# A change to a kernel

A Trainium2 kernel in raw Bass. Each change is traced through the code before it is run; then its result is given, and at the end why.

## The inputs

From the reference program:

~~~python
D_MODEL = 1024
BATCH = 1
SEQ = 1024
DEPTH = 1
DEC_BATCH = 8
DEC_SEQ = 8
PAST_LEN = 1024
PAGE_SIZE = 128
HEAD_DIM = 64
HEADS_PER_GROUP = 4
GROUPS = ((128, 1), (512, 4), (2048, 16))
N_GROUPS = 3
N_ATT_HEADS = N_GROUPS * HEADS_PER_GROUP
ATT_W = N_ATT_HEADS * HEAD_DIM
ATT_OUT_W = HEADS_PER_GROUP * HEAD_DIM
CONV_W = D_MODEL // 2
CONV_K = 3
D_FF = 4 * D_MODEL
N_BUCKETS = 32
MAX_DISTANCE = 2048
BLOCK = 128
EPS = 1e-6
SCALE = HEAD_DIM ** -0.5
SPLITS = (ATT_W, ATT_W, ATT_W, CONV_W, CONV_W, CONV_W, D_MODEL, D_MODEL)
PROJ_W = 3 * ATT_W + 3 * CONV_W + 2 * D_MODEL
kernel_name = "hybrid_dilated_attn_gated_conv_step"
_drawn_inputs = setup_inputs
def setup_inputs(seed: int = 0) -> dict:
    key = jax.random.key(seed)
    ks = jax.random.split(key, 20)
    f32 = jnp.float32
    n = lambda k, shape, s: jax.random.normal(k, shape, f32) * s
    wb = [min(win, PAST_LEN) for win, _ in GROUPS]
    return {
        "x_prompt": n(ks[0], (BATCH, SEQ, D_MODEL), 1.0),
        "x_sample": n(ks[1], (DEC_BATCH, DEC_SEQ, D_MODEL), 1.0),
        "cache_kv_g0": n(ks[2], (DEPTH, DEC_BATCH, wb[0], 2, HEADS_PER_GROUP, HEAD_DIM), 1.0),
        "cache_kv_g1": n(ks[3], (DEPTH, DEC_BATCH, wb[1], 2, HEADS_PER_GROUP, HEAD_DIM), 1.0),
        "cache_kv_g2": n(ks[4], (DEPTH, DEC_BATCH, wb[2], 2, HEADS_PER_GROUP, HEAD_DIM), 1.0),
        "state_conv": n(ks[5], (DEPTH, DEC_BATCH, CONV_K - 1, CONV_W), 1.0),
        "w_in": n(ks[6], (DEPTH, D_MODEL, PROJ_W), D_MODEL ** -0.5),
        "w_att_out": n(ks[7], (DEPTH, ATT_OUT_W, D_MODEL), ATT_OUT_W ** -0.5),
        "w_conv_out": n(ks[8], (DEPTH, CONV_W, D_MODEL), CONV_W ** -0.5),
        "w_o": n(ks[9], (DEPTH, D_MODEL, D_MODEL), D_MODEL ** -0.5),
        "conv_w": n(ks[10], (DEPTH, CONV_K, CONV_W), CONV_K ** -0.5),
        "conv_b": n(ks[11], (DEPTH, CONV_W), 0.02),
        "rel_bias": n(ks[12], (N_BUCKETS, N_ATT_HEADS), 0.5),
        "norm_mix": 1.0 + n(ks[13], (DEPTH, D_MODEL), 0.05),
        "norm_mlp": 1.0 + n(ks[14], (DEPTH, D_MODEL), 0.05),
        "w_ff1": n(ks[15], (DEPTH, D_MODEL, D_FF), D_MODEL ** -0.5),
        "w_ff2": n(ks[16], (DEPTH, D_FF, D_MODEL), D_FF ** -0.5),
        "norm_final": 1.0 + n(ks[17], (D_MODEL,), 0.05),
    }
def setup_inputs(seed=0):
    import zlib
    import numpy as np
    out = dict(_drawn_inputs(seed))
    spreads = {}
    factors = {'conv_b': 5.296}
    for name, (base, spread) in spreads.items():
        noise = np.random.default_rng([zlib.crc32(name.encode()), seed]).standard_normal(out[name].shape)
        drawn = base * np.exp(spread * noise) if base else spread * noise
        out[name] = __import__('jax').numpy.asarray(drawn.astype(out[name].dtype))
    for name, factor in factors.items():
        out[name] = (out[name] * factor).astype(out[name].dtype)
    return out
~~~

## The kernel

This version passes the check below. Parts that the changes do not touch are left out, as marked.

~~~python
from contextlib import ExitStack
import numpy as np
import concourse.bass as bass
from concourse import mybir
F32 = mybir.dt.float32
F32R = mybir.dt.float32r
ACT = mybir.ActivationFunctionType
ALU = mybir.AluOpType
AX_X = mybir.AxisListType.X
ds = bass.ds
P = 128
D = 1024
KD = D // P
SEQ = 1024
NB_S, T_S = 8, 8
SAMP = NB_S * T_S
TOK = SEQ + SAMP
TILES = 9
GROUPS = ((128, 1), (512, 4), (2048, 16))
NG, NH, HD = 3, 4, 64
ATT_W = NG * NH * HD
GW = NH * HD
CONV_W = 512
FC = CONV_W // P
D_FF = 4096
N_BUCKETS, MAX_DISTANCE = 32, 2048
EPS = 1e-6
SCALE = HD ** -0.5
NEG = -1e30
# ... lines 30 to 35 stand in the diff
S_QKV, S_PROMPT, S_SAMPLE, S_GATE, S_MIX, S_OUT, S_MLP, S_END = 0, 18, 30, 46, 54, 62, 70, 134
def bucket(dist):
    n = np.asarray(dist)
    exact = N_BUCKETS // 2
    large = exact + (np.log(np.maximum(n, 1) / exact) / np.log(MAX_DISTANCE / exact)
                     * (N_BUCKETS - exact)).astype(np.int32)
    return np.where(n < exact, n, np.minimum(large, N_BUCKETS - 1))
def bias_selector():
    sel = np.zeros((N_BUCKETS + 1, NG, TABLE), np.float32)
    for g, (win, dil) in enumerate(GROUPS):
        for w in range(TABLE):
            rel = DIAG0 - w
            if 0 <= rel <= win // dil:
                sel[bucket(rel * dil), g, w] = 1.0
            else:
                sel[N_BUCKETS, g, w] = NEG
    return sel.reshape(N_BUCKETS + 1, NG * TABLE)
# ... lines 53 to 64 left out
class Step:
    def __init__(self, c, *terms):
        self.c, self.terms, self.p = c, terms, c % 2
        self.s, self.before = c, c // 2
        for factor, reg in terms:
            self.s = reg * factor + self.s
            self.before = reg * (factor // 2) + self.before
    def __add__(self, n):
        return Step(self.c + n, *self.terms)
def flat(ap):
    return ap.rearrange("p o t -> p (o t)")
def above_zero(value):
# ... lines 77 to 83 stand in the diff
def build(nc, x_p, x_s, ckv, state, w_in, w_att, w_conv, w_o, conv_w, conv_b, rel_bias, g_mix,
          g_mlp, w_ff1, w_ff2, g_fin, selector, identity, y_p, y_s, kvp, conv_p, kvs, conv_s):
    es = ExitStack()
    base = 16640
    at = lambda name, shape, off, dt=F32: nc.alloc_sbuf_tensor_at(name, list(shape), dt, offset=base + off)
    RA, RB, RC, RW, RD = 0, 69632, 139264, 174080, 198656
    xhi = at("xhi", [P, KD, TOK], RA, F32R)
    xlo = at("xlo", [P, KD, TOK], RA + 34816, F32R)
    mhi = at("mhi", [P, KD, TOK], RA, F32R)
    mlo = at("mlo", [P, KD, TOK], RA + 34816, F32R)
# ... lines 94 to 98 left out
    onehot = at("onehot", [N_BUCKETS + 1, NG * TABLE], RC)
    btab = at("btab", [12, NG * TABLE], RC + 4608)
    relb = at("relb", [N_BUCKETS + 1, 12], RC + 9216)
    rows = at("rows", [20, CONV_W], RC + 9280)
    grow = at("grow", [KD, P], RC + 11328)
    toe2 = at("toe2", [P, NH, P], RC + 11840)
    bhi = at("bhi", [P, FC, TOK], RC, F32R)
    blo = at("blo", [P, FC, TOK], RC + 17408, F32R)
    x2 = at("x2", [P, KD, TOK], RC)
    ident = at("ident", [P, P], RD)
    cT = at("cT", [P, FC * 20], RD + 512)
    g2c = at("g2c", [P, KD], RD + 832)
# ... lines 111 to 114 left out
    us = at("us", [P, NB_S, T_S + 2], RD + 2400)
    csb = at("csb", [P, FC, 18], RD + 2720)
    bias_s = at("bias_s", [32, 1176], RD + 3008)
    cst = at("cst", [18, CONV_W], RD + 7712)
    cO = at("cO", [P, 2, NG, P], RD + 7712)
    cC = at("cC", [P, 2, NG, P], RD + 10784)
# ... lines 121 to 125 left out
    xt = at("xt", [P, TILES, D], RB)
# ... lines 127 to 129 left out
    tm = [at(f"tm{p}", [P, TILES, P], RB + 53760 + 4608 * p) for p in range(2)]
# ... lines 131 to 137 left out
    U = at("U", [P, FC, TOK], RB + 47104)
    z = at("z", [P, TOK], RB + 64512)
    kvc = at("kvc", [P, TILES, 2 * GW], RB)
    kTs = at("kTs", [P, 2, TILES * P], RB + 18432)
# ... lines 142 to 145 left out
    kst = at("kst", [P, 6, T_S], RB + 34432)
    vn = at("vn", [NG * T_S, GW], RB + 34624)
# ... lines 148 to 154 left out
    xp = [at(f"xp{p}", [P, TILES, P], RB + 8192 + 4608 * p) for p in range(2)]
# ... lines 156 to 168 left out
    bank = [es.enter_context(nc.psum_tensor(f"bank{i}", [P, 512], F32)) for i in range(8)]
    scratch = lambda name, shape: nc.dram_tensor(name, shape, F32, kind="Internal").ap()
    d_T = scratch("d_T", [3, ATT_W, TOK])
    d_tm = scratch("d_tm", [2, NG, TILES, P, GW])
    d_bt = scratch("d_bt", [12, NG, TABLE])
    d_skew = scratch("d_skew", [12, P * TABLE])
    d_toe2 = scratch("d_toe2", [NH, P, P])
    d_O = scratch("d_O", [NG * NH, HD, SEQ])
    d_st = scratch("d_st", [NG * NH, 16, P])
    d_c = scratch("d_c", [NG, NH, 8, P])
    d_m = scratch("d_m", [KD, P, TOK])
    def sem(name):
        return es.enter_context(nc.semaphore(name))
# ... lines 182 to 188 stand in the diff
    x_sq, rs_d, rs_a = sem("x_squares"), sem("rstd_by_dve"), sem("rstd_root")
    x_scaled, x_pe, x_hi, x_lo = sem("x_scaled"), sem("x_turned"), sem("x_hi"), sem("x_lo")
    stg_a = sem("stage_prompt_tail")
    stg_st = [sem("stage_stored0"), sem("stage_stored1")]
    tm_pe, tm_a, tm_d = sem("token_major_turned"), sem("token_major_by_act"), sem("token_major_by_dve")
    tm_st = [sem("token_major_stored0"), sem("token_major_stored1")]
    u_in = [sem("unit_in0"), sem("unit_in1")]
    s_pe, s_d, s_a = sem("scores"), sem("scores_biased"), sem("scores_exp")
    pt_pe, pt_a, pt_d = sem("probs_turned"), sem("probs_by_act"), sem("probs_by_dve")
    pv_pe, o_a, o_d = sem("values"), sem("out_by_act"), sem("out_by_dve")
    o_st = [sem("out_stored0"), sem("out_stored1")]
    cs_d, cs_pe, cs_ev, cs_st = sem("state_gathered"), sem("state_turned"), sem("state_copied"), sem("state_stored")
    z_a, z_d, b_hi, b_lo = sem("z_first_term"), sem("z_terms"), sem("b_hi"), sem("b_lo")
    cf_in, cf_d, cf_a, cf_st = sem("stats_in"), sem("coef_by_dve"), sem("coef_exp"), sem("coef_stored")
    q_zero, k_in, q_in, v_in = sem("q_zeroed"), sem("sample_keys_in"), sem("sample_queries_in"), sem("sample_values_in")
    kt_pe, kt_a, kt_d = sem("keys_turned"), sem("keys_by_act"), sem("keys_by_dve")
    xq_pe, xq_d, xq_a, rl_d = sem("sample_scores"), sem("sample_biased"), sem("sample_exp"), sem("sample_sums")
    sv_pe, sn_d, so_pe, ats_a = sem("sample_values"), sem("sample_normed"), sem("sample_out_turned"), sem("sample_out")
    mb_d, m_st = sem("gated_convolution"), sem("gates_stored")
    cm_in, cm_d, at_hi, at_lo = sem("combine_in"), sem("combined"), sem("att_hi"), sem("att_lo")
    res_in, mix_in = [sem("residual_in0"), sem("residual_in1")], [sem(f"mix_in{j}") for j in range(KD)]
    res_pe, res_d = sem("residual_turned"), sem("residual_copied")
    mt_p, m_hi, m_lo = sem("mixed"), sem("m_hi"), sem("m_lo")
    sq_a, sqa_p, h_hi, h_lo = sem("x2_squares"), sem("squares_added"), sem("h_hi"), sem("h_lo")
    ones_p, n2_pe, r2_d = sem("ones_set"), sem("norm2_sum"), sem("norm2")
    f_rel, f_hi, f_lo, y_d = sem("relu"), sem("f_hi"), sem("f_lo"), sem("mlp_added")
    gf_in, one_p, yT_d, sqf_a, ssf_p = sem("g_final_in"), sem("one_set"), sem("y_weighted"), sem("y_squares"), sem("y_squares_added")
    yn_pe, yn_d, yr_a = sem("y_norms"), sem("y_rstd"), sem("y_root")
    yt_pe, yt_a, yt_d = sem("y_turned"), sem("y_normed_by_act"), sem("y_normed_by_dve")
    y_st = [sem(f"y_stored{i}") for i in range(3)]
# ... lines 219 to 256 left out
    def _(sp):
        def weights(src, nk, st_):
            if above_zero(st_.s - 1):
                sp.wait_ge(w_lo, st_.s - 1)
            sp.dma_start(wr[st_.p][:, 0:nk, :], src).then_inc(w_raw[st_.p], 16)
        for t in range(TILES):
            if t < 8:
                sp.dma_start(xt[:, t, :], x_p[0, t * P:(t + 1) * P, :]).then_inc(x_in[t], 16)
            else:
                sp.dma_start(xt[0:SAMP, 8, :], xs_dram).then_inc(x_in[t], 16)
            if t in (2, 5):
# ... lines 268 to 311 stand in the diff
            for k in range(6):
                weights(W_IN[:, :, ds(i * ATT_W + (ATT_W + k * P), P)], KD, Step(6 + k, (6, i)))
        def unit_weights(g, i, p):
            weights(W_IN[:, :, ds(i * (2 * P) + (prompt_col[g] + p * P), P)], KD, Step(S_PROMPT + 4 * g + p, (2, i)))
        for p in range(2):
            sp.wait_ge(stg_st[p], 16 * 4)
            sp.wait_ge(tm_st[p], tm_total(p) + 16 * TM_STORES[0])
        sp.wait_ge(toe_st, 16 * 13)
        def unit(g, i, p):
            h = i * 2 + p
# ... lines 322 to 324 left out
            sp.dma_start(qT[p][:], d_T[0, rows_, 0:SEQ]).then_inc(u_in[p], 16)
            sp.dma_start(kT[p][:], d_T[1, rows_, 0:SEQ]).then_inc(u_in[p], 16)
            sp.dma_start(vU[p][:], d_tm[1, g, 0:8, :, ds(i * (2 * HD) + p * HD, HD)].rearrange("i p e -> p i e")).then_inc(u_in[p], 16)
            if g == 2:
                sp.dma_start(bU[p][:, P:2 * P], d_toe2[ds(h, 1)].rearrange("h p c -> (h p) c")).then_inc(u_in[p], 16)
            else:
                skewed = d_skew[ds(i * 2 + (NH * g + p), 1), P - 1:P - 1 + (TABLE - 1) * P]
                sp.dma_start(bU[p][:], skewed.rearrange("h (p c) -> (h p) c", c=TABLE - 1)[:, 0:2 * P]).then_inc(u_in[p], 16)
# ... lines 333 to 347 left out
        def conv_weights(b):
            weights(W_CONV[:, :, ds(b * P, P)], FC, Step(S_SAMPLE, (2, b)))
# ... lines 350 to 357 left out
        def query_loads(b):
            for h in range(NH):
                half = 64 * (h % 2)
                sp.dma_start(qbd[half:half + 64, h // 2::2, h * T_S:(h + 1) * T_S],
                             d_T[0].rearrange("(g h e) t -> h e g t", g=NG, h=NH)[h, :, :, ds(b * T_S + SEQ, T_S)]).then_inc(q_in, 16)
            sp.dma_start(kst[:], d_T[1].rearrange("(j p) t -> p j t", p=P)[:, :, ds(b * T_S + SEQ, T_S)]).then_inc(q_in, 16)
        def value_loads(b):
# ... lines 365 to 369 left out
            for g in range(NG):
                sp.dma_start(vn[g * T_S:(g + 1) * T_S, :], d_tm[1, g, 8, ds(b * T_S, T_S), :]).then_inc(v_in, 16)
        def combine_loads(n):
            for hp in range(2):
                sp.dma_start(cO[:, hp, :, :],
                             d_O.rearrange("(g q h) e t -> q (h e) g t", g=NG, q=2)[hp, :, :, ds(n * P, P)]).then_inc(cm_in, 16)
                for h2 in range(2):
                    sp.dma_start(cC[64 * h2:64 * h2 + 64, hp, :, :],
                                 bass.AP(d_c.tensor, n * P + (2 * hp + h2) * SEQ, [[0, 64], [NH * SEQ, NG], [1, P]])).then_inc(cm_in, 16)
# ... lines 379 to 389 left out
        for k in range(2):
            for g in range(NG):
                stats = lambda h: ((g * NH + h) * 16 + 8 * k) * P
                dil = GROUPS[g][1]
                run = P // dil
                if g == 0:
                    sp.dma_start(cf[:, 3 * k, :], bass.AP(d_st.tensor, stats(0), [[16 * P, NH], [P, 8], [1, P]])).then_inc(cf_in, 16)
                else:
                    for h in range(NH):
                        sp.dma_start(cf[8 * h:8 * h + 8, 3 * k + g, :],
                                     bass.AP(d_st.tensor, stats(h), [[run, 8], [SEQ // dil, dil], [1, run]])).then_inc(cf_in, 16)
        sp.wait_ge(cs_st, 32)
        def sequence_loads(b):
# ... lines 403 to 410 left out
            if isinstance(b, int):
                sp.wait_ge(cf_d, 14)
                for g in range(NG):
                    sp.dma_start(d_c[g].rearrange("h t c -> (h t) c"), cf[:, 13 + g, :]).then_inc(cf_st, 16)
                sp.wait_ge(cf_st, 48)
            else:
                wait_apart(sp, tab_in, (cm_d, b * 3 - 3))
# ... lines 418 to 457 left out
        with nc.allow_non_contiguous_dma(reason="one column per 128 features"):
# ... lines 459 to 467 left out
        for t in range(TILES):
# ... lines 469 to 477 left out
    def _(pe):
# ... lines 479 to 491 left out
                last = pe.matmul(bank[c][:, 0:n], wl[st_.p][:, k, :], a, start=False, stop=(k == nk - 1))
            if k1 in (None, nk):
                last.then_inc(ready, 1)
        def late(st_, hi, lo, split, ks):
            def tile(k):
                if k == 0:
                    pe.wait_ge(split, ks[0])
                if k in ks:
                    pe.wait_ge(split, k + 1)
            for c in range(3):
# ... lines 502 to 523 stand in the diff
                    last = pe.transpose(bank[3 + n % 4][:, k * P:k * P + w],
                                        xt[0:w, t, (4 * half + k) * P:(4 * half + k + 1) * P], ident[0:w, 0:w])
                last.then_inc(x_pe, 1)
        def turn(kv, k, grp):
            if grp == 0:
# ... lines 529 to 545 stand in the diff
        with pe.Fori(0, 2) as i:
            for k in range(6):
                for c in range(3):
                    chunk(Step(6 + k, (6, i)), KD, c, xhi, xlo)
                    if k:
                        turn(i * 6 + (k - 1), k - 1, c)
            for c in range(3):
                turn(i * 6 + 5, 5, c)
        def scores(g, i, p, j):
            if j == 0:
# ... lines 556 to 567 left out
        def turn_probs(g, i, p, j):
# ... lines 569 to 571 left out
            for n in (2 * j, 2 * j + 1):
                c0 = (n % 2) * 256
                if blocks(g)[n]:
                    pe.transpose(out[:, c0:c0 + P], pS[:, n, 0:P], ident[:])
                last = pe.transpose(out[:, c0 + P:c0 + 256], pS[:, n, P:2 * P], ident[:])
# ... lines 577 to 587 left out
        def turn_stats(g, i, p):
            ring_free(g, i, p, 4)
            pe.transpose(bank[6 + (5 * p + 4) % 2][0:16, 0:P], st[p][:], ident[:]).then_inc(pt_pe, 1)
        pe.wait_ge(tm_d, 24)
        pe.wait_ge(tm_a, 12)
        for g in range(NG):
            if g == 2:
                pe.wait_ge(cs_d, 2)
                pe.wait_ge(s_d, 64)
                for f in range(FC):
                    last = pe.transpose(bank[3][0:18, f * P:(f + 1) * P], csb[:, f, :], ident[:])
# ... lines 599 to 619 left out
        def turn_keys(b, j):
# ... lines 621 to 623 left out
            for n, (hp, tile) in enumerate(KEYS[j]):
                last = pe.transpose(bank[6 + j % 2][:, n * P:(n + 1) * P], kvc[:, tile, hp * P:(hp + 1) * P], ident[:])
            last.then_inc(kt_pe, 1)
        def sample_scores(b):
# ... lines 628 to 635 left out
            for g in range(NG):
# ... lines 637 to 644 left out
        def turn_sample_probs(b):
            wait_apart(pe, tab_in, (kt_d, b * 4 + 2))
            pe.wait_ge(xq_a, b * 3 + 3)
            for n, c0 in enumerate([0] + [152 + P * m for m in range(8)]):
                pe.transpose(bank[7][:, 32 * n:32 * n + 32], xs[:, c0:c0 + P], ident[0:32, 0:32])
            pe.transpose(bank[7][0:24, 288:320], xs[:, P:P + 24], ident[0:32, 0:32]).then_inc(kt_pe, 1)
        def sample_values(b):
            pe.wait_ge(v_in, b * 112 + 112)
            wait_apart(pe, tab_in, (kt_d, b * 4 + 4))
            pe.matmul(bank[3][0:32, 0:GW], pTs[0:24, 288:320], vn[:], start=True, stop=False)
            for n in range(TILES):
                last = pe.matmul(bank[3][0:32, 0:GW], pTs[:, 32 * n:32 * n + 32], kvc[:, n, GW:2 * GW],
                                 start=False, stop=(n == TILES - 1))
            last.then_inc(sv_pe, 1)
        def turn_sample_out(b):
            wait_apart(pe, tab_in, (sn_d, b + 1))
            for hp in range(2):
                last = pe.transpose(bank[4][:, 32 * hp:32 * hp + 32], osn[:, hp * P:(hp + 1) * P], ident[0:32, 0:32])
            last.then_inc(so_pe, 1)
        def sample(b):
            st0 = Step(S_SAMPLE, (2, b))
            if isinstance(b, int):
                for c in range(3):
                    chunk(st0, FC, c, bhi, blo)
                for j in range(5):
                    turn_keys(b, j)
            else:
                turn_keys(b, 0)
                turn_keys(b, 1)
                chunk(st0, FC, 0, bhi, blo)
# ... lines 675 to 677 left out
                chunk(st0, FC, 1, bhi, blo)
                turn_keys(b, 4)
                chunk(st0, FC, 2, bhi, blo)
# ... lines 681 to 694 left out
        with pe.Fori(0, 4) as i:
            for p in range(2):
# ... lines 697 to 701 left out
                for t in range(TILES):
                    w = rows_of(t)
                    last = pe.transpose(bank[3 + t // 4][:, (t % 4) * P:(t % 4) * P + w], xp[p][0:w, t, :], ident[0:w, 0:w])
# ... lines 705 to 752 left out
        for t in range(TILES):
            w = rows_of(t)
            pe.wait_ge(yT_d, 3 * KD - 3 + sum((t * P + w) > t0 for t0, _ in CH))
            for half in range(2):
# ... lines 757 to 759 left out
                for k in range(4):
                    last = pe.transpose(bank[n % 6][0:w, k * P:(k + 1) * P], yT[:, 4 * half + k, t * P:t * P + w], ident[:])
                last.then_inc(yt_pe, 1)
            if t == 2:
# ... lines 764 to 766 left out
                for v in range(TILES):
                    cut = slice(v * P, v * P + rows_of(v))
                    pe.matmul(bank[6][0:rows_of(v), v:v + 1], ssf[:, cut], one[:], start=True, stop=False)
                    last = pe.matmul(bank[6][0:rows_of(v), v:v + 1], sqf[1][:, cut], one[:], start=False, stop=True)
                last.then_inc(yn_pe, 1)
    @block.scalar
    def _(act):
        def split_hi(st_, nk):
            act.wait_ge(w_raw[st_.p], st_.before * 16 + 16)
            if above_zero(st_.s * 3 - 3):
                act.wait_ge(ready, st_.s * 3 - 3)
# ... lines 778 to 789 stand in the diff
            act.wait_ge(x_in[t], 16)
            if t:
                act.wait_ge(x_sq, t)
            act.activation(junk[0:w, :], xt[0:w, t, :], ACT.Square, accum_out=ssq[0:w, t:t + 1]).then_inc(x_sq, 1)
        def root_x(n):
            act.wait_ge(rs_d, 5 * n + 1)
            act.activation(rst[:, 1, 3 * n:3 * n + 3], rst[:, 0, 3 * n:3 * n + 3], ACT.Sqrt).then_inc(rs_a, 1)
        def split_x_hi(t):
            w = rows_of(t)
            for half in range(2):
                n = 2 * t + half
                act.wait_ge(x_pe, n + 1)
                act.activation(xhi[:, 4 * half:4 * half + 4, t * P:t * P + w],
                               bank[3 + n % 4][:].rearrange("p (k t) -> p k t", k=4)[:, :, 0:w], ACT.Copy).then_inc(x_hi, 1)
# ... lines 804 to 816 left out
        def token_major(kv, i, k):
            act.wait_ge(tm_pe, kv * 3 + 2)
            act.wait_ge(tm_st[k % 2], tm_before(k, i))
            act.activation(tm[k % 2][:, 4:8, :], bank[4][:].rearrange("p (i c) -> p i c", i=4), ACT.Copy).then_inc(tm_a, 1)
        def token_major_store(kv, i, k):
# ... lines 822 to 827 left out
            def part(out):
                return out.rearrange("l b n k h e -> (l b n) k (h e)")[:, ds(i, 1), cols].rearrange("n k c -> n (k c)")
            act.dma_start(part(kvs[g]), tm[p][0:SAMP, 8, :]).then_inc(tm_st[p], 16)
            out = part(kvp[g])
# ... lines 832 to 839 left out
        def qkv_step(st_, d_part, k, kv, i):
            p, g = k % 2, k // 2
            split_hi(st_ + 1, KD)
            if above_zero(st_.before * 16):
                act.wait_ge(stg_st[p], st_.before * 16)
            if kv is not None:
                act.wait_ge(tm_pe, i * 18 + 3 * max(k - 1, 0))
            chunk_in(st_, 0)
            act.activation(*stage_chunk(p, g, 0), ACT.Copy).then_inc(taken[0], 1)
            if kv is not None and k:
                token_major(kv - 1, i, k - 1)
            chunk_in(st_, 2)
            act.activation(*stage_chunk(p, g, 2), ACT.Copy).then_inc(stg_a, 1)
            act.activation(stg[p][:, SEQ:TOK], bank[2][:, SEQ - CH[2][0]:CH[2][1]], ACT.Copy).then_inc(taken[2], 1)
            act.wait_ge(stg_a, st_.s + 1)
            for c in range(3):
                act.wait_ge(taken[c], st_.s + 1)
# ... lines 857 to 863 stand in the diff
                qkv_step(Step(6 + k, (6, i)), d_T[ds(i + 1, 1)].rearrange("o f t -> (o f) t"), k, i * 6 + k, i)
            token_major(i * 6 + 5, i, 5)
            token_major_store(i * 6 + 5, i, 5)
        def exps(g, i, p, j):
            for n in (2 * j, 2 * j + 1):
                lo = 0 if blocks(g)[n] else P
                act.wait_ge(s_d, i * 16 + (32 * g + 8 * p + n + 1))
                act.activation(pS[:, n, lo:2 * P], pS[:, n, lo:2 * P], ACT.Exp, bias=st[p][:, n:n + 1], scale=-1.0,
                               accum_out=st[p][:, 8 + n:9 + n]).then_inc(s_a, 1)
        def prompt_chunk(g, st_, f, c):
            t0, n = CH[c]
            if g == 0 and c != 1:
# ... lines 876 to 879 left out
                act.activation(col(U, f, FC, t0, t0 + n), bank[c][:, 0:n], ACT.Copy).then_inc(taken[c], 1)
            if g == 2:
                act.wait_ge(taken[c], st_.s + 1)
                act.activation(col(bhi, f, FC, t0, t0 + n), z[:, t0:t0 + n], ACT.Copy).then_inc(b_hi, 1)
        def probs_act(g, i, p, j):
# ... lines 885 to 887 left out
            act.activation(*probs_copy(g, j, bank[6 + (5 * p + j) % 2]), ACT.Copy).then_inc(pt_a, 1)
        for g in range(NG):
            if g == 2:
                act.wait_ge(toe_st, 16 * 13)
# ... lines 892 to 894 left out
            with act.Fori(0, 2) as i:
                for p in range(2):
                    st_ = Step(S_PROMPT + 4 * g + p, (2, i))
                    f, u = i * 2 + p, i * 2 + (4 * g + p)
                    if g == 2:
                        act.wait_ge(b_lo, f * 3)
                        cz = f * 20
                        act.activation(z[:], col(U, f, FC, 0, TOK), ACT.Identity, scale=cT[:, ds(cz + 18, 1)],
                                       bias=cT[:, ds(cz + 19, 1)]).then_inc(z_a, 1)
# ... lines 904 to 918 left out
                    act.activation(*out_copy(g, p, 1), ACT.Copy).then_inc(o_a, 1)
                    act.wait_ge(pt_pe, i * 10 + (20 * g + 5 * p + 5))
                    act.activation(stT[p][:], bank[6 + (5 * p + 4) % 2][0:16, 0:P], ACT.Copy).then_inc(pt_a, 1)
# ... lines 922 to 926 left out
        def keys_act(b, j):
            act.wait_ge(kt_pe, b * 6 + (j + 1))
            if j < 4:
                c0 = P + 512 * (j % 2)
                act.activation(kTs[:, j // 2, c0:c0 + 512], bank[6][:], ACT.Copy).then_inc(kt_a, 1)
            else:
                act.activation(kTs[:, :, 0:P], bank[6][:, 0:256].rearrange("p (k c) -> p k c", k=2), ACT.Copy).then_inc(kt_a, 1)
        def coefficients_act():
            for g in range(NG):
                act.wait_ge(cf_d, 3 + g)
                act.activation(cf[:, 7 + g, :], cf[:, 7 + g, :], ACT.Exp).then_inc(cf_a, 1)
        def combined_hi(n):
            act.wait_ge(cf_st, 48)
            act.wait_ge(cm_d, n * 3 + 3)
            act.activation(athi[:, :, ds(n * P, P)], cS[:], ACT.Copy).then_inc(at_hi, 1)
        def sample_out(b):
            act.wait_ge(so_pe, b + 1)
            for h in range(NH):
                half, hp = 64 * (h % 2), h // 2
                act.activation(ats[half:half + 64, hp, ds(b * T_S, T_S)],
                               bank[4][half:half + 64, 32 * hp + 8 * h:32 * hp + 8 * h + 8], ACT.Copy).then_inc(ats_a, 1)
        def sample(b):
# ... lines 949 to 954 left out
            act.activation(bb[:, 0:352], bank[0][:, 0:352], ACT.Copy).then_inc(taken[0], 1)
# ... lines 956 to 960 left out
            act.activation(bb[:, 720:TOK], bank[2][:, 0:368], ACT.Copy).then_inc(taken[2], 1)
            split_hi(st0 + 2, KD)
            act.wait_ge(xq_d, b * 4 + 4)
            for k, (c0, w) in enumerate(((0, 152), (152, 512), (664, 512))):
                act.activation(xs[:, c0:c0 + w], xs[:, c0:c0 + w], ACT.Exp, bias=sm[:, 3:4], scale=-1.0,
# ... lines 966 to 983 left out
        def gate_act(i, p):
            j, st_ = i * 2 + p, Step(S_GATE + p, (2, i))
            split_hi(st_ + 1, KD)
            if isinstance(i, int) and p == 0:
# ... lines 988 to 990 left out
                act.activation(athi[:, :, SEQ:TOK], ats[:], ACT.Copy).then_inc(at_hi, 1)
# ... lines 992 to 1002 left out
        def m_split_hi(j, p):
            act.wait_ge(mt_p, j + 1)
            act.activation(col(mhi, j, KD, 0, TOK), mt[p][:], ACT.Copy).then_inc(m_hi, 1)
# ... lines 1006 to 1013 left out
        with act.Fori(0, 4) as i:
            for p in range(2):
# ... lines 1016 to 1019 left out
                act.activation(col(hhi, j, KD, 0, TOK), col(x2, j, KD, 0, TOK), ACT.Copy, scale=g2c[:, ds(j, 1)]).then_inc(h_hi, 1)
                wait_apart(act, tab_in, (sqa_p, j))
                act.activation(sq2[:], col(x2, j, KD, 0, TOK), ACT.Square).then_inc(sq_a, 1)
        def up_act(q, i, p):
            st_ = Step(S_MLP + p, (16, q), (2, i))
            split_hi(st_ + 1, KD)
            for c, (t0, n) in enumerate(CH):
# ... lines 1027 to 1032 left out
                act.activation(col(fhi, i * 2 + p, KD, t0, t0 + n), r[:, 0:n], ACT.Copy).then_inc(f_hi, 1)
# ... lines 1034 to 1045 left out
        def squares(i, p):
# ... lines 1047 to 1052 left out
            else:
                wait_apart(act, tab_in, (y_d, i * 6 + 3 * (3 * KD + p + 1)), (ssf_p, j - 1))
# ... lines 1055 to 1066 left out
        act.activation(rst[:, 1, 0:TILES], rst[:, 0, 0:TILES], ACT.Sqrt).then_inc(yr_a, 1)
        act.wait_ge(yn_d, 6)
        for t in range(TILES):
# ... lines 1070 to 1073 left out
            act.activation(yt[t % 3][0:w, 0:512], bank[(2 * t) % 6][0:w, :], ACT.Copy,
                           scale=rst[0:w, 4, t:t + 1]).then_inc(yt_a, 1)
    @block.vector
    def _(dve):
# ... lines 1078 to 1082 left out
        def chunk_in(st_, c):
            dve.wait_ge(ready, st_.s * 3 + (c + 1))
        def rstd(sem_d, base, sem_a, roots, sl):
            v, root, r, t, y = (rst[sl[0], k, sl[1]] for k in (0, 1, 4, 2, 3))
            dve.wait_ge(sem_a, roots)
            dve.reciprocal(r, root).then_inc(sem_d, 1)
            dve.wait_ge(sem_d, base + 1)
            dve.scalar_tensor_tensor(t, r, 1.0, r, ALU.mult, ALU.mult).then_inc(sem_d, 1)
            dve.wait_ge(sem_d, base + 2)
            dve.scalar_tensor_tensor(y, t, -0.5, v, ALU.mult, ALU.mult).then_inc(sem_d, 1)
# ... lines 1093 to 1101 stand in the diff
            dve.tensor_scalar(rst[:, 0, cut], ssq[:, cut], 1.0 / D, EPS, ALU.mult, ALU.add).then_inc(rs_d, 1)
            rstd(rs_d, 5 * n + 1, rs_a, n + 1, (slice(None), cut))
        def scale_x(t):
            w = rows_of(t)
            dve.scalar_tensor_tensor(xt[0:w, t, :], xt[0:w, t, :], rst[0:w, 4, t:t + 1], gb[0:w, :],
                                     ALU.mult, ALU.mult).then_inc(x_scaled, 1)
        def split_x_lo(t):
            w = rows_of(t)
            for half in range(2):
                n = 2 * t + half
                cut = (slice(None), slice(4 * half, 4 * half + 4), slice(t * P, t * P + w))
                dve.wait_ge(x_hi, n + 1)
                dve.tensor_tensor(xlo[cut], bank[3 + n % 4][:].rearrange("p (k t) -> p k t", k=4)[:, :, 0:w],
                                  f32(xhi[cut]), ALU.subtract).then_inc(x_lo, 1)
        rstd_x(0)
        dve.wait_ge(gb_in, 16)
# ... lines 1118 to 1138 left out
        def qkv_step(st_, k, kv, i):
            p, g = k % 2, k // 2
            split_lo(st_ + 1, KD)
            if kv is not None and k:
                token_major(kv - 1, i, k - 1, 0)
            if above_zero(st_.before * 16):
                dve.wait_ge(stg_st[p], st_.before * 16)
            if kv is not None:
                dve.wait_ge(tm_pe, i * 18 + 3 * max(k - 1, 0))
            chunk_in(st_, 1)
# ... lines 1149 to 1155 stand in the diff
                qkv_step(Step(6 + k, (6, i)), k, i * 6 + k, i)
            token_major(i * 6 + 5, i, 5, 0)
            token_major(i * 6 + 5, i, 5, 2)
        def bias_scores(g, i, p, j):
            if j == 0:
                dve.wait_ge(u_in[p], i * 64 + 64 * (2 * g + 1))
                dve.wait_ge(pt_pe, i * 10 + (20 * g + 5 * p))
            wait_apart(dve, tab_in, (s_pe, i * 8 + (16 * g + 4 * p + j + 1)))
            for n in (2 * j, 2 * j + 1):
                lo = 0 if blocks(g)[n] else P
                c0 = (n % 2) * 256
                dve.tensor_tensor_reduce(pS[:, n, lo:2 * P], bank[3 + j % 2][:, c0 + lo:c0 + 256], bU[p][:, lo:2 * P],
                                         -SCALE, HUGE, ALU.add, ALU.min, st[p][:, n:n + 1]).then_inc(s_d, 1)
        def z_terms(f, i):
            w = lambda k: cT[:, ds(f * 20 + (16 + k), 1)]
            last = lambda n: dve.wait_ge(z_d, f * 6 + n)
            dve.tensor_copy(us[:, :, 0:2], cT[:, ds(f * 20, 16)].rearrange("p (b k) -> p b k", k=2)).then_inc(z_d, 1)
            dve.tensor_copy(us[:, :, 2:2 + T_S], col(U, f, FC, SEQ, TOK).rearrange("p (b t) -> p b t", t=T_S)).then_inc(z_d, 1)
            zs = z[:, SEQ:TOK].rearrange("p (b t) -> p b t", t=T_S)
            dve.wait_ge(z_a, f + 1)
            for k in (1, 0):
                last(2 if k else 4)
                dve.scalar_tensor_tensor(z[:, 2 - k:SEQ], col(U, f, FC, 0, SEQ - 2 + k), w(k), z[:, 2 - k:SEQ],
                                         ALU.mult, ALU.add).then_inc(z_d, 1)
                dve.scalar_tensor_tensor(zs, us[:, :, k:k + T_S], w(k), zs, ALU.mult, ALU.add).then_inc(z_d, 1)
            last(6)
        def prompt_chunk(g, st_, f, c):
            t0, n = CH[c]
            if g == 0 and c == 1:
# ... lines 1185 to 1188 left out
                dve.tensor_copy(col(U, f, FC, t0, t0 + n), bank[c][:, 0:n]).then_inc(taken[c], 1)
            if g == 1:
                chunk_in(st_, c)
                u = col(U, f, FC, t0, t0 + n)
                dve.tensor_tensor(u, bank[c][:, 0:n], u, ALU.mult).then_inc(taken[c], 1)
            if g == 2:
# ... lines 1195 to 1197 left out
                dve.tensor_tensor(col(blo, f, FC, t0, t0 + n), z[:, t0:t0 + n], f32(col(bhi, f, FC, t0, t0 + n)),
# ... lines 1199 to 1203 left out
        for g in range(NG):
# ... lines 1205 to 1207 left out
            if g == 2:
                dve.tensor_copy(csb[:, :, 0:2], U[:, :, SEQ - 2:SEQ]).then_inc(cs_d, 1)
                dve.tensor_copy(csb[:, :, 2:18].rearrange("p f (b k) -> p f b k", k=2),
                                U[:, :, SEQ:TOK].rearrange("p f (b t) -> p f b t", t=T_S)[:, :, :, T_S - 2:T_S]).then_inc(cs_d, 1)
# ... lines 1212 to 1242 left out
        def coefficient_exponents():
# ... lines 1244 to 1248 left out
            for g in range(NG):
                dve.tensor_tensor(like(T(7 + g), g), like(T(6), g), by_token(T(g), g), ALU.subtract).then_inc(cf_d, 1)
        def coefficients():
            for g in range(NG):
# ... lines 1253 to 1261 left out
            for g in range(NG):
# ... lines 1263 to 1282 left out
        def sample(b):
# ... lines 1284 to 1291 left out
            wait_apart(dve, tab_in, (xq_pe, b + 1), (kt_pe, b * 6))
            for k, (c0, w, src) in enumerate(((0, 152, 3), (152, 512, 4), (664, 512, 5))):
                dve.tensor_tensor_reduce(xs[:, c0:c0 + w], bank[src][0:32, 0:w], bias_s[:, c0:c0 + w],
                                         -SCALE, HUGE, ALU.add, ALU.min, sm[:, k:k + 1]).then_inc(xq_d, 1)
# ... lines 1296 to 1323 left out
        dve.wait_ge(sb_in, 16 * 33)
# ... lines 1325 to 1364 left out
        with dve.Fori(0, 4) as i:
            for p in range(2):
# ... lines 1367 to 1373 left out
                dve.scalar_tensor_tensor(col(hlo, j, KD, 0, TOK), col(x2, j, KD, 0, TOK), g2c[:, ds(j, 1)],
# ... lines 1375 to 1436 left out
        rstd(yn_d, 2, yr_a, 1, (slice(None), slice(0, TILES)))
        for t in range(TILES):
            w = rows_of(t)
            dve.wait_ge(yt_pe, 2 * t + 2)
            if t >= 3:
                dve.wait_ge(y_st[t % 3], 16 * (t // 3))
            dve.tensor_scalar(yt[t % 3][0:w, 512:D], bank[(2 * t + 1) % 6][0:w, :], rst[0:w, 4, t:t + 1], None,
                              ALU.mult).then_inc(yt_d, 1)
    @block.gpsimd
    def _(pool):
        pool.memset(relb[N_BUCKETS:N_BUCKETS + 1, :], 1.0).then_inc(relb_one, 1)
        pool.wait_ge(relb_one, 1)
        pool.memset(ssq[:], 1.0).then_inc(ssq_one, 1)
        pool.wait_ge(ssq_one, 1)
# ... lines 1451 to 1456 stand in the diff
        pool.wait_ge(q_zero, 1)
        for j in range(KD):
            for c in range(3):
                pool.wait_ge(taken[c], S_MIX + 1 + j)
            pool.wait_ge(mix_in[j], 16)
            pool.tensor_tensor(mt[j % 2][:], mt[j % 2][:], ml[j][:], ALU.add).then_inc(mt_p, 1)
            pool.wait_ge(mt_p, j + 1)
        pool.wait_ge(at_lo, 9)
        pool.wait_ge(q_zero, 1)
        pool.memset(ones[:], 1.0).then_inc(ones_p, 1)
# ... lines 1467 to 1480 left out
_INS = ["x_prompt", "x_sample", "cache_kv_g0", "cache_kv_g1", "cache_kv_g2", "state_conv", "w_in", "w_att_out",
        "w_conv_out", "w_o", "conv_w", "conv_b", "rel_bias", "norm_mix", "norm_mlp", "w_ff1", "w_ff2", "norm_final"]
_OUTS = [(1, SEQ, D), (NB_S, T_S, D), (1, 1, 128, 2, 4, 64), (1, 1, 512, 2, 4, 64), (1, 1, 1024, 2, 4, 64),
         (1, 1, 2, CONV_W), (1, NB_S, T_S, 2, 4, 64), (1, NB_S, T_S, 2, 4, 64), (1, NB_S, T_S, 2, 4, 64),
         (1, NB_S, 2, CONV_W)]
def kernel(**inputs):
# ... lines 1487 to 1493 left out
    given["selector"] = bias_selector()
    given["identity"] = _np.eye(P, dtype=_np.float32)
# ... lines 1496 to 1499 left out
    build(nc, args["x_prompt"], args["x_sample"], [args[f"cache_kv_g{g}"] for g in range(NG)], args["state_conv"],
          args["w_in"][0], args["w_att_out"][0], args["w_conv_out"][0], args["w_o"][0], args["conv_w"], args["conv_b"],
          args["rel_bias"], args["norm_mix"], args["norm_mlp"], args["w_ff1"][0], args["w_ff2"][0], args["norm_final"],
          args["selector"], args["identity"], o[0], o[1], o[2:5], o[5], o[6:9], o[9])
    r = _run(nc, [arrays], core_ids=[0])
    return tuple(r.results[0][f"out_{i}_dram"] for i in range(len(_OUTS)))
~~~

## The check

Each version is built for the chip and then run in the instruction-level simulator with its race detector on. The run must end, and the outputs must be finite and agree with the reference within bounds. A version can fail by a data race, a semaphore race, a deadlock, NaN or inf, wrong values, a read of memory that it has not written, or a refusal by the build. The simulator fills memory that was never written with NaN and refuses most reads of bytes that still belong to an earlier tile.

## Change 1, to the kernel above

~~~diff
--- before.py
+++ after.py
@@ -30,6 +30,7 @@
 HUGE = 3e38
 CH = ((0, 352), (352, 368), (720, 368))
 TABLE = 384
+WARM = (24, 3)
 DIAG0 = 255
 COL_Q, COL_B, COL_C, COL_H, COL_GA, COL_GB = 0, 2304, 2816, 3328, 3840, 4864
 PROJ_W = 5888
@@ -77,7 +78,7 @@
     return not isinstance(value, int) or value > 0
 def wait_apart(eng, tab_in, *waits):
     values = [v if isinstance(v, int) else eng.compute_val(v) for _, v in waits]
-    eng.wait_ge(tab_in, 16 * 7)
+    eng.wait_ge(tab_in, 16 * 6)
     for (sem, _), value in zip(waits, values):
         if above_zero(value):
             eng.wait_ge(sem, value)
@@ -182,7 +183,7 @@
     w_raw = [sem("weights_in0"), sem("weights_in1")]
     w_hi, w_lo, ready = sem("weights_hi"), sem("weights_lo"), sem("chunk_ready")
     taken = [sem(f"chunk{c}_taken") for c in range(3)]
-    tab_in, gb_in, x_in = sem("tables_in"), sem("g_mix_in"), [sem(f"x_in{t}") for t in range(TILES)]
+    id_in, tab_in, gb_in, x_in = sem("identity_in"), sem("tables_in"), sem("g_mix_in"), [sem(f"x_in{t}") for t in range(TILES)]
     relb_one, ssq_one, toe_neg, sbias_neg = sem("mask_row_set"), sem("ssq_set"), sem("toeplitz_masked"), sem("sample_bias_masked")
     bt_pe, bt_a, bt_st, const_d = sem("table_multiplied"), sem("table_copied"), sem("table_stored"), sem("constants_copied")
     toe_in, toe_st, sb_in = sem("toeplitz_in"), sem("toeplitz_stored"), sem("sample_bias_in")
@@ -268,44 +269,15 @@
                 k = t // 5
                 weights(W_IN[:, :, k * P:(k + 1) * P], KD, Step(k))
             if t == 0:
-                sp.dma_start(ident[:], identity).then_inc(tab_in, 16)
-                sp.dma_start(onehot[:], selector).then_inc(tab_in, 16)
-                sp.dma_start(relb[0:N_BUCKETS, :], rel_bias).then_inc(tab_in, 16)
-                sp.dma_start(rows[0:16, :], state.rearrange("l b k c -> (l b k) c")).then_inc(tab_in, 16)
-                sp.dma_start(rows[16:19, :], conv_w[0]).then_inc(tab_in, 16)
-                sp.dma_start(rows[19:20, :], conv_b).then_inc(tab_in, 16)
-                sp.dma_start(grow[:], g_mlp[0].rearrange("(k p) -> k p", p=P)).then_inc(tab_in, 16)
+                sp.dma_start(ident[:], identity).then_inc(id_in, 16)
             if t == 1:
                 sp.dma_start(gb[:], bass.AP(g_mix.tensor, 0, [[0, P], [1, D]])).then_inc(gb_in, 16)
-        sp.wait_ge(bt_st, 16)
-        table = lambda g, h: ((g * NH + h) * NG + g) * TABLE
-        for g in range(NG):
-            for h in range(NH):
-                sp.dma_start(d_skew[g * NH + h].rearrange("(p c) -> p c", c=TABLE),
-                             bass.AP(d_bt.tensor, table(g, h), [[0, P], [1, TABLE]])).then_inc(toe_st, 16)
-        sp.wait_ge(toe_st, 16 * 12)
-        sp.wait_ge(toe_neg, 1)
-        for h in range(NH):
-            for r in range(2):
-                sp.dma_start(toe2[64 * r:64 * r + 64, h, 64 * r:64 * r + 64],
-                             bass.AP(d_skew.tensor, (2 * NH + h) * P * TABLE + DIAG0, [[TABLE - 1, 64], [1, 64]])).then_inc(toe_in, 16)
-        sp.wait_ge(toe_in, 16 * 8)
-        sp.dma_start(d_toe2.rearrange("h p c -> p h c"), toe2[:]).then_inc(toe_st, 16)
-        sp.wait_ge(sbias_neg, 1)
-        rowh = NG * TABLE
-        sp.dma_start(bias_s[:, 0:136], bass.AP(d_skew.tensor, P - 1, [[P * TABLE, NH], [TABLE - 1, T_S], [1, 136]])).then_inc(sb_in, 16)
-        with nc.allow_non_contiguous_dma(reason="a few single biases"):
-            for t in range(T_S):
-                r, q = t % 4, t // 4
-                part = bias_s[t:32:T_S, :]
-                sp.dma_start(part[:, 152 + P * r:152 + P * r + P],
-                             bass.AP(d_bt.tensor, table(1, 0) + 127 - q, [[rowh, NH], [1, P]])).then_inc(sb_in, 16)
-                sp.dma_start(part[:, 136 + r:144:4],
-                             bass.AP(d_bt.tensor, table(1, 0) + DIAG0 - q, [[rowh, NH], [1, 2]])).then_inc(sb_in, 16)
-                sp.dma_start(part[:, 664 + P * r + 64 * q:664 + P * r + 64 * q + 64],
-                             bass.AP(d_bt.tensor, table(2, 0) + 191, [[rowh, NH], [1, 64]])).then_inc(sb_in, 16)
-                sp.dma_start(part[:, 144 + t:145 + t],
-                             bass.AP(d_bt.tensor, table(2, 0) + DIAG0, [[rowh, NH], [1, 1]])).then_inc(sb_in, 16)
+            sp.dma_start(onehot[:], selector).then_inc(tab_in, 16)
+            sp.dma_start(relb[0:N_BUCKETS, :], rel_bias).then_inc(tab_in, 16)
+            sp.dma_start(rows[0:16, :], state.rearrange("l b k c -> (l b k) c")).then_inc(tab_in, 16)
+            sp.dma_start(rows[16:19, :], conv_w[0]).then_inc(tab_in, 16)
+            sp.dma_start(rows[19:20, :], conv_b).then_inc(tab_in, 16)
+            sp.dma_start(grow[:], g_mlp[0].rearrange("(k p) -> k p", p=P)).then_inc(tab_in, 16)
         for k in range(2, 6):
             weights(W_IN[:, :, k * P:(k + 1) * P], KD, Step(k))
         with sp.Fori(0, 2) as i:
@@ -502,22 +474,21 @@
                 chunk(st_, KD, c, hi, lo, tile if c == 0 else None, 0, ks[0])
             for c in range(3):
                 chunk(st_, KD, c, hi, lo, tile if c == 0 else None, ks[0], KD)
-        pe.wait_ge(tab_in, 16 * 7)
-        pe.wait_ge(relb_one, 1)
-        for g in range(NG):
-            pe.matmul(bank[3 + g][0:12, 0:TABLE], relb[:], onehot[:, g * TABLE:(g + 1) * TABLE],
-                      start=True, stop=True).then_inc(bt_pe, 1)
-        for f in range(FC):
-            pe.transpose(bank[6][:, 20 * f:20 * f + 20], rows[:, f * P:(f + 1) * P], ident[0:20, 0:20])
-        pe.transpose(bank[6][:, 80:88], grow[:], ident[0:KD, 0:KD]).then_inc(bt_pe, 1)
+        def tables():
+            pe.wait_ge(x_lo, 2 * TILES)
+            pe.wait_ge(tab_in, 16 * 6)
+            pe.wait_ge(relb_one, 1)
+            for g in range(NG):
+                pe.matmul(bank[3 + g][0:12, 0:TABLE], relb[:], onehot[:, g * TABLE:(g + 1) * TABLE],
+                          start=True, stop=True).then_inc(bt_pe, 1)
+            for f in range(FC):
+                pe.transpose(bank[6][:, 20 * f:20 * f + 20], rows[:, f * P:(f + 1) * P], ident[0:20, 0:20])
+            pe.transpose(bank[6][:, 80:88], grow[:], ident[0:KD, 0:KD]).then_inc(bt_pe, 1)
         def turn_x(t):
             w = rows_of(t)
             pe.wait_ge(x_scaled, t + 1)
             for half in range(2):
                 n = 2 * t + half
-                if n == 0:
-                    pe.wait_ge(bt_a, 3)
-                    pe.wait_ge(const_d, 2)
                 if above_zero(n - 3):
                     pe.wait_ge(x_lo, n - 3)
                 for k in range(4):
@@ -529,17 +500,25 @@
                 pe.wait_ge(stg_a, kv + 7)
                 for c in range(3):
                     pe.wait_ge(taken[c], kv + 7)
-                pe.wait_ge(x_lo, 2 * TILES)
+                pe.wait_ge(bt_a, 3)
+                pe.wait_ge(const_d, 2)
             wait_apart(pe, tab_in, (tm_a if grp == 1 else tm_d, kv if grp == 1 else kv * 2))
             for i in range(4 * grp, min(4 * grp + 4, TILES)):
                 w = rows_of(i)
                 last = pe.transpose(bank[3 + grp][0:w, (i % 4) * P:(i % 4) * P + P], stg[k % 2][:, i * P:i * P + w], ident[:])
             last.then_inc(tm_pe, 1)
+        def keep_warm(n):
+            for _ in range(n):
+                pe.matmul(bank[7][:, 0:P], ident[:], ident[:], start=True, stop=True)
+        pe.wait_ge(id_in, 16)
+        keep_warm(WARM[0])
         for c in range(3):
             for t in range(3 * c, 3 * c + 3):
                 turn_x(t)
+                keep_warm(WARM[1])
             pe.wait_ge(x_lo, 6 * c + 6)
             chunk(Step(0), KD, c, xhi, xlo)
+        tables()
         for s in range(1, 6):
             for c in range(3):
                 chunk(Step(s), KD, c, xhi, xlo)
@@ -778,12 +757,6 @@
             act.activation(wh[st_.p][:, 0:nk, :], wr[st_.p][:, 0:nk, :], ACT.Copy).then_inc(w_hi, 1)
         def chunk_in(st_, c):
             act.wait_ge(ready, st_.s * 3 + (c + 1))
-        act.wait_ge(bt_pe, 3)
-        for g in range(NG):
-            act.activation(btab[:, g * TABLE:(g + 1) * TABLE], bank[3 + g][0:12, 0:TABLE], ACT.Copy,
-                           scale=1.0 / SCALE).then_inc(bt_a, 1)
-        act.wait_ge(bt_a, 3)
-        act.dma_start(d_bt.rearrange("h g w -> h (g w)"), btab[:]).then_inc(bt_st, 16)
         act.wait_ge(ssq_one, 1)
         def square_x(t):
             w = rows_of(t)
@@ -857,7 +830,14 @@
             act.dma_start(d_part[k * P:(k + 1) * P, :], stg[p][:]).then_inc(stg_st[p], 16)
             if kv is not None and k:
                 token_major_store(kv - 1, i, k - 1)
-        for k in range(6):
+        qkv_step(Step(0), d_T[0], 0, None, 0)
+        act.wait_ge(bt_pe, 3)
+        for g in range(NG):
+            act.activation(btab[:, g * TABLE:(g + 1) * TABLE], bank[3 + g][0:12, 0:TABLE], ACT.Copy,
+                           scale=1.0 / SCALE).then_inc(bt_a, 1)
+        act.wait_ge(bt_a, 3)
+        act.dma_start(d_bt.rearrange("h g w -> h (g w)"), btab[:]).then_inc(bt_st, 16)
+        for k in range(1, 6):
             qkv_step(Step(k), d_T[0], k, None, 0)
         with act.Fori(0, 2) as i:
             for k in range(6):
@@ -1093,9 +1073,6 @@
             dve.wait_ge(sem_d, base + 3)
             dve.scalar_tensor_tensor(r, y, 1.5, r, ALU.add, ALU.mult).then_inc(sem_d, 1)
             dve.wait_ge(sem_d, base + 4)
-        dve.wait_ge(bt_pe, 4)
-        dve.tensor_copy(cT[:], bank[6][:, 0:80]).then_inc(const_d, 1)
-        dve.tensor_copy(g2c[:], bank[6][:, 80:88]).then_inc(const_d, 1)
         def rstd_x(n):
             dve.wait_ge(x_sq, 3 * n + 3)
             cut = slice(3 * n, 3 * n + 3)
@@ -1149,7 +1126,11 @@
             dve.tensor_copy(*stage_chunk(p, g, 1)).then_inc(taken[1], 1)
             if kv is not None and k:
                 token_major(kv - 1, i, k - 1, 2)
-        for k in range(6):
+        qkv_step(Step(0), 0, None, 0)
+        dve.wait_ge(bt_pe, 4)
+        dve.tensor_copy(cT[:], bank[6][:, 0:80]).then_inc(const_d, 1)
+        dve.tensor_copy(g2c[:], bank[6][:, 80:88]).then_inc(const_d, 1)
+        for k in range(1, 6):
             qkv_step(Step(k), k, None, 0)
         with dve.Fori(0, 2) as i:
             for k in range(6):
@@ -1451,6 +1432,35 @@
         pool.memset(toe2[:], NEG / SCALE).then_inc(toe_neg, 1)
         pool.wait_ge(toe_neg, 1)
         pool.memset(bias_s[:], NEG / SCALE).then_inc(sbias_neg, 1)
+        pool.wait_ge(bt_st, 16)
+        table = lambda g, h: ((g * NH + h) * NG + g) * TABLE
+        for g in range(NG):
+            for h in range(NH):
+                pool.dma_start(d_skew[g * NH + h].rearrange("(p c) -> p c", c=TABLE),
+                             bass.AP(d_bt.tensor, table(g, h), [[0, P], [1, TABLE]])).then_inc(toe_st, 16)
+        pool.wait_ge(toe_st, 16 * 12)
+        pool.wait_ge(toe_neg, 1)
+        for h in range(NH):
+            for r in range(2):
+                pool.dma_start(toe2[64 * r:64 * r + 64, h, 64 * r:64 * r + 64],
+                             bass.AP(d_skew.tensor, (2 * NH + h) * P * TABLE + DIAG0, [[TABLE - 1, 64], [1, 64]])).then_inc(toe_in, 16)
+        pool.wait_ge(toe_in, 16 * 8)
+        pool.dma_start(d_toe2.rearrange("h p c -> p h c"), toe2[:]).then_inc(toe_st, 16)
+        pool.wait_ge(sbias_neg, 1)
+        rowh = NG * TABLE
+        pool.dma_start(bias_s[:, 0:136], bass.AP(d_skew.tensor, P - 1, [[P * TABLE, NH], [TABLE - 1, T_S], [1, 136]])).then_inc(sb_in, 16)
+        with nc.allow_non_contiguous_dma(reason="a few single biases"):
+            for t in range(T_S):
+                r, q = t % 4, t // 4
+                part = bias_s[t:32:T_S, :]
+                pool.dma_start(part[:, 152 + P * r:152 + P * r + P],
+                             bass.AP(d_bt.tensor, table(1, 0) + 127 - q, [[rowh, NH], [1, P]])).then_inc(sb_in, 16)
+                pool.dma_start(part[:, 136 + r:144:4],
+                             bass.AP(d_bt.tensor, table(1, 0) + DIAG0 - q, [[rowh, NH], [1, 2]])).then_inc(sb_in, 16)
+                pool.dma_start(part[:, 664 + P * r + 64 * q:664 + P * r + 64 * q + 64],
+                             bass.AP(d_bt.tensor, table(2, 0) + 191, [[rowh, NH], [1, 64]])).then_inc(sb_in, 16)
+                pool.dma_start(part[:, 144 + t:145 + t],
+                             bass.AP(d_bt.tensor, table(2, 0) + DIAG0, [[rowh, NH], [1, 1]])).then_inc(sb_in, 16)
         pool.wait_ge(pv_pe, 24)
         pool.wait_ge(sbias_neg, 1)
         pool.memset(qbd[:], 0.0).then_inc(q_zero, 1)
~~~

### Trace

1. The diff, hunk by hunk.
- `WARM = (24, 3)` is new.
- `wait_apart` waits for `tab_in` at 16 * 6 = 96 instead of 112.
- A new semaphore `id_in` is added.
- SP queue: `ident` now increments `id_in`. The six loads of `onehot`, `relb`, `rows` (three parts) and `grow` move. The Toeplitz and sample-bias DMAs leave SP.
- PE: the table matmuls become `tables()` (banks 3 to 6), called after the first three chunks. `turn_x` loses its waits on `bt_a` and `const_d`, and `turn` gains them in place of `x_lo`. `keep_warm` writes bank 7.
- ACT: the copy into `btab` and the store to `d_bt` move after `qkv_step(Step(0), ...)`.
- DVE: the copies into `cT` and `g2c` move after its own step 0.
- Pool queue: the `d_skew`, `toe2`, `d_toe2` and `bias_s` DMAs are added after the memsets.

2. Question: how often do the six moved loads run? The enclosing line is `for t in range(TILES):`, at eight spaces, and its body stands at twelve. `if t == 0:` and `if t == 1:` are at twelve, with their bodies at sixteen. The added `sp.dma_start(onehot[:], selector).then_inc(tab_in, 16)` is at twelve, as are the other five. The following `for k in range(2, 6):` is back at eight. The six loads are therefore statements of the loop body outside both conditionals, and they run for every t from 0 to 8. The old lines stood at sixteen, inside `if t == 0:`, and ran once.

3. Counting by hand.
- t = 0: the `xt` tile 0 load, `ident` on `id_in`, then six loads. `tab_in` is due 96.
- t = 1: the `xt` tile 1 load, `gb`, then the same six loads into the same bytes. `tab_in` is due 192.
- t = 4: six loads again, 480 due in all.
- t = 8: the last six. The total is 54 DMAs and 864.

The count on which every reader waits, 96, corresponds to one trip only.

4. Is anything between trip 0's write of `onehot` and trip 1's write of it ordering them? On SP, between the two issues, stand the `relb`, `rows` and `grow` DMAs, the `xt` tile 1 load and the `gb` load. None of these is a wait. At t = 2 and 5, `weights(...)` is called with k = 0 and 1. Its guard `above_zero(st_.s - 1)` is false for s = 0 and s = 1, so no wait comes from there either. The Trainium skill's page on DMA states that two DMAs through the same engine and queue are not ordered in their writes, and that only the completion semaphore orders them. SP never waits on `tab_in` in the printed loop. Trip 1's write of `onehot` at RC (33 partitions, 4608 bytes each) can thus land while trip 0's write is in flight. That is a write-write conflict on the same SBUF bytes, and it recurs for `relb[0:32]`, the three parts of `rows`, and `grow`. That both writes carry the same values does not order them.

5. Do the readers conflict too? `tables()` waits `pe.wait_ge(x_lo, 2 * TILES)` and `pe.wait_ge(tab_in, 16 * 6)`, then reads `relb`, `onehot`, `rows` and `grow`. The `x_lo` wait implies that all nine `xt` tiles arrived, and tile 8's load precedes trip 8's six loads on the queue, which may still be in flight. The value 96 is covered by any 96 increments out of 864, and they need not be those of one trip's six loads. So PE reads of `onehot` are unordered against the write of trip 8: a read-write race, and also a wait that different increments can meet. Both arise later in the run than step 4, since PE reaches them only after all of x has been turned.

6. Later reuse of RC: `bhi` starts at the same offset as `onehot`. That reuse comes much later.

7. Does `id_in` cover the identity? The only increment is the load at t = 0, and PE waits 16 before `keep_warm(WARM[0])`, the first printed use of `ident` on PE. PE is the only engine seen to read `ident`, and its stream carries the wait forward. Nothing is lost there.

8. `keep_warm` writes `bank[7][:, 0:P]`, start and stop both True, with fp32 operands of 128 by 128. Turned x uses banks 3 + n % 4, which are 3 to 6, and the chunks use banks 0 to 2. No reader of bank 7 runs in this phase; `turn_sample_probs` writes it later on the same engine, where matmuls finish in program order.

9. Do banks 3 to 6 clash in `tables()`? All 18 `x_lo` increments come after DVE read each bank, and each of those follows ACT's `x_hi` read. Afterwards `turn` waits `bt_a` 3 and `const_d` 2 before its first transposes into banks 3 to 5. The dropped `x_lo` wait of `turn` is subsumed by the one in `tables()`.

10. Could the reordering deadlock? PE finishes chunk 0 of every column range, then the tables, then step 1. ACT and DVE each run their step 0 first, needing `ready` from PE's step 0 and `w_raw[1]` for the next split, then wait `bt_pe` at 3 and 4, which PE supplies before step 1. Pool waits `bt_st`, which ACT's store raises, and SP still waits `toe_st` at 16 * 13, which Pool raises with 12 + 1 DMAs. No cycle appears.

11. The Pool chain keeps its waits: `toe_st` 192, `toe_neg`, `toe_in` 128, `sbias_neg`. The `sb_in` total is 1 + 8 * 4 = 33, matching `dve.wait_ge(sb_in, 16 * 33)`.

12. Weighing. The repeated loads in the `t` loop write the same SBUF bytes nine times with no wait between trips, on every schedule, from t = 1 on. The loose `tab_in` threshold is a semaphore race as well, but its wait is met later. The forecast is that a data race on the table buffers will be reported first, with a semaphore race on `tab_in` the next likeliest report.

Verdict before the run: it fails with a data race (chance of passing: 6 in 100).

### Result

The version failed with a data race.

~~~text
RaceCondition: Single-core race (core 0)
WRITE(onehot_61) without proper synchronization with prior op WRITE(onehot_61) that updates tables_in to 16, but this WRITE only waited on tables_in >= 0. Both are SDMA packets (numbered per (queue, engine) ring, over the whole run, in the order their producers registered them): prior is packets on HWDGE queue of SP (qSPDynamicHW) engines 0,1,2,3,4,5,6,7,8,9,10 (#2 on engine 0); current is packets on HWDGE queue of SP (qSPDynamicHW) engines 0,1,2,3,4,5,6,7,8,9,10 (#10 on engine 0): same ring (engine 0), but no packet from #2 up to (not including) #10 carries DMB or WB, and a bit on the later p [cut]
Prior Instruction I-158 :  SP DMACopy out=[dt.float32@onehot_61_set:[[1152, 33], [1, 1152]]] in=[dt.float32@in_selector_dram_set:[[1152, 33], [1, 1152]]] queue=qSPDynamicHW mode=Copy oob_is_err=True cce_op=AluOpType.bypass single_packet=False ant_dge_precooked=True  update:S[tables_in]+=16
Current Instruction I-166 :  SP DMACopy out=[dt.float32@onehot_61_set:[[1152, 33], [1, 1152]]] in=[dt.float32@in_selector_dram_set:[[1152, 33], [1, 1152]]] queue=qSPDynamicHW mode=Copy oob_is_err=True cce_op=AluOpType.bypass single_packet=False ant_dge_precooked=True  update:S[tables_in]+=16
~~~

## Trying a fix

Steps 2 to 4 found it. Prior I-158 is the `onehot` load of t = 0, raising `tables_in` to 16; current I-166 is t = 1's, which waited only for >= 0. Ring positions #2 and #10 order nothing. The message is cut. The six loads must run once.

~~~diff
--- before.py
+++ after.py
@@ -273,10 +273,10 @@
             if t == 1:
                 sp.dma_start(gb[:], bass.AP(g_mix.tensor, 0, [[0, P], [1, D]])).then_inc(gb_in, 16)
-            sp.dma_start(onehot[:], selector).then_inc(tab_in, 16)
-            sp.dma_start(relb[0:N_BUCKETS, :], rel_bias).then_inc(tab_in, 16)
-            sp.dma_start(rows[0:16, :], state.rearrange("l b k c -> (l b k) c")).then_inc(tab_in, 16)
-            sp.dma_start(rows[16:19, :], conv_w[0]).then_inc(tab_in, 16)
-            sp.dma_start(rows[19:20, :], conv_b).then_inc(tab_in, 16)
-            sp.dma_start(grow[:], g_mlp[0].rearrange("(k p) -> k p", p=P)).then_inc(tab_in, 16)
+        sp.dma_start(onehot[:], selector).then_inc(tab_in, 16)
+        sp.dma_start(relb[0:N_BUCKETS, :], rel_bias).then_inc(tab_in, 16)
+        sp.dma_start(rows[0:16, :], state.rearrange("l b k c -> (l b k) c")).then_inc(tab_in, 16)
+        sp.dma_start(rows[16:19, :], conv_w[0]).then_inc(tab_in, 16)
+        sp.dma_start(rows[19:20, :], conv_b).then_inc(tab_in, 16)
+        sp.dma_start(grow[:], g_mlp[0].rearrange("(k p) -> k p", p=P)).then_inc(tab_in, 16)
         for k in range(2, 6):
             weights(W_IN[:, :, k * P:(k + 1) * P], KD, Step(k))
~~~

At eight spaces the six loads follow the `t` loop and run once, so `tab_in` ends at 96, exactly what `tables()` and `wait_apart` await. They precede `weights` for k = 2, the first printed call whose guard waits, so no deadlock arises. The remaining risk is a second fault hidden by the first, in the Pool DMAs or in a left-out reader of the tables. The printed waits on `toe_st`, `sb_in`, `bt_a` and `const_d` make that unlikely. Chance of passing: 87 in 100.

The patched version passed the check.

The pass confirms that the named pair is gone and that no second fault was reported; the patched version was not run on a chip. The patch cures the fault, since each table load is issued once, and adds no order. It keeps the rest of the change. "The six loads must run once" is too strong: repeated loads with waits between trips and readers waiting for 864 would also be ordered.

## Why change 1 failed

The deciding rule is the Trainium skill's DMA page: issue order leaves two DMAs' writes unordered; only a completion wait orders them. Formerly `if t == 0:` kept the loads single.

On a chip the named pair writes the same source bytes, so that overlap alone likely leaves the right values. A shared count can be a real hazard, since later loads' increments can fill it before an earlier load has landed; here `tables()` first waits for `x_lo`, and so for tile 8's load. Actual harm is not run.

The trace in hindsight. The forecast before the run was right: a data race on the table buffers came first. Steps 2 and 4 decided it and hold. Recounted: 9 * 6 = 54 loads, 54 * 16 = 864, 30 * 16 = 480 after t = 4, and 1152 * 4 = 4608 bytes. Step 5, the loose `tab_in` count, was not reported; the patched version does not have it, as six loads give exactly 96. The pass also fits steps 7 to 11 (bank 7, banks 3 to 6, no cycle, the Pool counts), whose changes it keeps; step 10 leaned on partly omitted engine code.

To carry over. When DMA loads are moved near a loop, read their indentation and multiply the trips by the increments: a total above the largest awaited value can expose repeated writes to one buffer, which issue order on a queue does not order.
